# A change to a kernel

A Trainium2 kernel in raw Bass. Each change is traced through the code before it is run; then its result is given, and at the end why.

## The inputs

From the reference program:

~~~python
D_MODEL = 1024
BATCH = 1
SEQ = 256
DEPTH = 1
MIX_WIDTH = D_MODEL
MOBA_HEAD_DIM = 64
MOBA_WIDTH = MIX_WIDTH // 2
MOBA_HEADS = MOBA_WIDTH // MOBA_HEAD_DIM
MOBA_BLOCK = 256
MOBA_TOPK = 3
MOBA_Q_CHUNK = 64
GDN_HEAD_DIM = 128
GDN_WIDTH = MIX_WIDTH - MOBA_WIDTH
GDN_HEADS = GDN_WIDTH // GDN_HEAD_DIM
GDN_CONV = 4
GDN_CHUNK = 64
N_GROUPS = 4
EXPERTS_PER_GROUP = 8
EXPERT_TOPK = 2
EXPERT_FF = D_MODEL // 4
RMS_EPS = 1e-6
IN_SPLITS = (MOBA_WIDTH, MOBA_WIDTH, MOBA_WIDTH, 3 * GDN_WIDTH, GDN_WIDTH, GDN_HEADS, GDN_HEADS)
IN_PROJ_WIDTH = 3 * MOBA_WIDTH + 4 * GDN_WIDTH + 2 * GDN_HEADS
GRID_W = 64
CTX_LEN = 256
HEAD_DIM = 64
A_HEADS = 8
A_KV_HEADS = 2
A_WINDOW = 128
A_BLOCK = 128
B_HEADS = 8
NA_MAX_KH = 8
NA_KW = 16
NA_ROW_BLOCK = 2
A_WIDTH = A_HEADS * HEAD_DIM
A_KV_WIDTH = A_KV_HEADS * HEAD_DIM
B_WIDTH = B_HEADS * HEAD_DIM
MIX_WIDTH_2 = A_WIDTH + B_WIDTH
IN_COLS = A_WIDTH + 2 * A_KV_WIDTH + 3 * B_WIDTH
N_MOD = 6
ROPE_BASE = 10000.0
EPS = 1e-6
def setup_inputs(seed=0):
    out = dict(first_inputs(seed))
    for name, value in second_inputs(seed + 1).items():
        if name != "x":
            out[name + "_2"] = value
    return out
def setup_inputs(seed=0):
    import zlib
    import numpy as np
    out = dict(_drawn_inputs(seed))
    spreads = {}
    factors = {'gdn_norm': 3.549,
     'final_norm': 2.919,
     'b_mod_2': 3.455,
     'norm1_g_2': 6.725,
     'qn_a_2': 8.0,
     'kn_a_2': 8.0,
     'sink_a_2': 8.0,
     'qn_b_2': 8.0,
     'kn_b_2': 8.0,
     'rpb_b_2': 25.646,
     'on_a_2': 13.955,
     'on_b_2': 19.901,
     'norm2_g_2': 3.933}
    for name, (base, spread) in spreads.items():
        noise = np.random.default_rng([zlib.crc32(name.encode()), seed]).standard_normal(out[name].shape)
        drawn = base * np.exp(spread * noise) if base else spread * noise
        out[name] = __import__('jax').numpy.asarray(drawn.astype(out[name].dtype))
    for name, factor in factors.items():
        out[name] = (out[name] * factor).astype(out[name].dtype)
    return out
~~~

## The kernel

This version passes the check below. Parts that the changes do not touch are left out, as marked.

~~~python
from contextlib import ExitStack
import concourse.bass as bass
import numpy as np
from concourse import mybir
F32 = mybir.dt.float32
F32R = mybir.dt.float32r
I32 = mybir.dt.int32
ALU = mybir.AluOpType
ACT = mybir.ActivationFunctionType
AX = mybir.AxisListType.X
P = 128
T = 256
NB = T // P
# ... lines 14 to 20 left out
GH, GD = 4, 128
# ... lines 22 to 31 left out
AH, BH, HD = 8, 8, 64
# ... lines 33 to 46 left out
def constants():
# ... lines 48 to 83 left out
    put("columns", np.where(ok, 0.0, -BIG).reshape(NB, P, T).transpose(1, 0, 2).reshape(P, NB * T))
# ... lines 85 to 102 left out
def two_blocks(nc, consts, where, i, out):
    with ExitStack() as ctx:
        def sb(name, shape, dt=F32):
            return ctx.enter_context(nc.sbuf_tensor(name, shape, dt))
        def sem(name):
            return ctx.enter_context(nc.semaphore(name))
        C = sb("consts", [P, consts.shape[1]])
        def c(name):
            a, n = where[name]
            return C[:, a:a + n]
# ... lines 113 to 159 left out
        Wc = ar(0, NB * GH, HB)
        BTm = ar(17956, 2, NB * GH, HB)
        qk, v_nat, z = ar(4096, 8, T), ar(6144, NB, 512), ar(7168, NB, 512)
        g = ar(8192, GQKV, T)
        convin = ar(11264, GQKV, T + 3)
        bv, DU, PT = ar(11264, NB, GH, P), ar(12288, NB, GH, P), ar(13312, NB, GH, P)
        sq = ar(14372, 8, T)
        Xc, Yc, Y = ar(14372, NB * GH, HB), ar(14884, NB * GH, HB), ar(15396, NB, GH, P)
        BTc, BTx = ar(16420, NB * GH, HB), ar(16932, NB * GH, HB)
        kdec, S1, R = ar(17444, GH, P), ar(17956, GH, P), ar(18468, GH, P)
        o = ar(18980, NB, GH, P)
        mS, mE, mP = ar(20004, 2, 384), ar(20772, 2, 384), ar(21540, 2, 384)
        mixT = ar(22308, 8, T)
        mp = ar(24356, 2, 512)
        rows = ar(25636, P)
        padr = ar(25764, 1024)
        gbc = ar(26788, 2, D)
        xslot = ar(0, 4, SLOT)
        h2, xT = ar(8192, NB, D), ar(20004, KD, T)
        XT = ar(12288, KD, P)
        sg, hid, hidT, CT = ar(13312, FF), ar(13568, FF), ar(13824, FF), ar(14080, NB * P)
        Pd, PdC = ar(14336, NB, EPG, SLOTS), ar(14592, NB, EPG, SLOTS)
        Ysb = ar(14848, 2, 512)
        posall, comball = ar(15872, NB, ROUNDS * NE), ar(16384, NB, ROUNDS * NE)
        ffn_bc, fin_bc = ar(16896, D), ar(17920, D)
        rt = ar(18944, 1024)
        sqc, sqx = ar(8192, NB, D), ar(22180, NB, D)
        hnc, hTc = ar(12288, NB, D), ar(22176, KD, T)
        cA = ar(24224, NB, 256)
        cB = ar(20004, NB, 1024)
        cw, cw_ka = ar(16896, KD, CTX_W), ar(10240, KD, 256)
        first_places = {4: (xjunk[:].rearrange("p a b -> p (a b)"), ar(24480, 1024)), 5: (ar(14848, 1024), ar(15872, 1024)), 6: (ar(20004, 1024), ar(21028, 1024)),
                        7: (ar(13312, 1024), ar(25636, 1024))}
        hTx = ar(0, KD, T)
        E2, PT2 = ar(24740, 4, 512), ar(22052, 4, 512)
        sqo, sqs = ar(4096, 2, 4, P), ar(5120, 4, P)
        oT, h3T = ar(2048, KD, T), ar(0, KD, T)
        hnx = ar(4096, NB, D)
        xgain = ar(24736, NB, D)
        pA = ar(8192, NB, 768)
        pB = ar(9728, NB, 1536)
        keys_a, qaT, keys_b, qbT = ar(15360, 1, 2 * T), ar(15872, 4, T), ar(16896, 4, 2 * T), ar(18944, 4, T)
        kaT, kcaT, kbT, kcbT = keys_a[:, :, 0:T], keys_a[:, :, T:2 * T], keys_b[:, :, 0:T], keys_b[:, :, T:2 * T]
        o_scaled, share_cols, share_rows = ar(5632, 512), ar(12800, AH, HD), ar(13312, 512)
        bias = (ar(6144, BH, T), ar(0, BH, T))
        sq_kca, sq_kcb, sq_rows = ar(16384, NB, 128), ar(15360, NB, 512), ar(14336, NB, 512)
        t0, t1 = ar(12800, 512), ar(13312, 512)
        fhid, fsg = ar(6144, 2, 512), ar(7168, 2, 512)
        tabs = ar(13824, 4, NB, HD)
        grows = ar(17444, NB, 512)
        PSV = [ctx.enter_context(nc.psum_tensor(f"psv{n}", [P, 512], F32)) for n in range(3)]
        PSA = [ctx.enter_context(nc.psum_tensor(f"psa{n}", [P, 512], F32)) for n in range(3)]
        PSX = [ctx.enter_context(nc.psum_tensor(f"psx{n}", [P, 512], F32)) for n in range(2)]
        rpb_pad = nc.dram_tensor("rpb_pad", (BH, 1024), F32, kind="Internal").ap()
        out_sum_ready, out_sum_added = sem("out_sum_ready"), sem("out_sum_added")
        tokens_gained = sem("tokens_gained")
        route_gained, logits_ready = map(sem, ("route_gained", "logits_ready"))
        halves_scaled, parts_squared = sem("halves_scaled"), sem("parts_squared")
# ... lines 218 to 224 stand in the diff
        moe_unit_used, moe_onehots_picked = sem("moe_unit_used"), sem("moe_onehots_picked")
        ctx_landed, ctx_ready, ctx_copied = map(sem, ("ctx_landed", "ctx_ready", "ctx_copied"))
        ctx_a_landed, ctx_a_ready, ctx_a_copied = map(sem, ("ctx_a_landed", "ctx_a_ready", "ctx_a_copied"))
        unit_landed = [sem(f"unit_landed{n}") for n in range(NS)]
        expert_landed = [sem(f"expert_landed{n}") for n in range(MU)]
        first_landed = {n: sem(f"first_landed{n}") for n in first_places}
        squares_done, rows_normed, pad_done, silu_done, conv_done, qk_squares_done, qk_normed = map(
            sem, ("squares_done", "rows_normed", "pad_done", "silu_done", "conv_done", "qk_squares_done", "qk_normed"))
        log_decay_done, decay_rows_done, decay_exp_done, decay_arg_done, decay_done, csil_ready, csil_done, softplus_req, softplus_done = map(
            sem, ("log_decay_done", "decay_rows_done", "decay_exp_done", "decay_arg_done", "decay_done", "csil_ready", "csil_done", "softplus_req",
                  "softplus_done"))
        corner_zeroed, s_swapped = sem("corner_zeroed"), sem("s_swapped")
        level_masked, moba_values_done, moba_values_copied = map(sem, ("level_masked", "moba_values_done", "moba_values_copied"))
        moba_max_done, moba_exp_done, moba_probs_done, delta_out_done, first_block_done = map(
            sem, ("moba_max_done", "moba_exp_done", "moba_probs_done", "delta_out_done", "first_block_done"))
        route_exp_req, route_exp_done, chosen_done, trips_ready = map(
            sem, ("route_exp_req", "route_exp_done", "chosen_done", "trips_ready"))
        moe_onehots_done, moe_tokens_ready, moe_tokens_copied, moe_scatter_ready, moe_scatter_copied, moe_gate_up_done, moe_silu_done, moe_hidden_done, moe_hidden_turned, moe_hidden_copied, moe_down_done, moe_down_copied, moe_sums_ready, moe_sums_added = map(
            sem, ("moe_onehots_done", "moe_tokens_ready", "moe_tokens_copied", "moe_scatter_ready", "moe_scatter_copied", "moe_gate_up_done", "moe_silu_done", "moe_hidden_done", "moe_hidden_turned", "moe_hidden_copied", "moe_down_done",
                  "moe_down_copied", "moe_sums_ready", "moe_sums_added"))
        scores2_done, exps2_done, turned2_done, probs2_copied, heads_squared = map(sem, ("scores2_done", "exps2_done", "turned2_done", "probs2_copied", "heads_squared"))
        upper_done, lower_done, columns_split = map(sem, ("upper_done", "lower_done", "columns_split"))
        gates_projected, gates_copied = sem("gates_projected"), sem("gates_copied")
        in1_upper_done, in1_lower_done = sem("in1_upper_done"), sem("in1_lower_done")
        in2_upper_done, in2_lower_done, in2_unit_used, tokens_upper_done, tokens_split = map(
            sem, ("in2_upper_done", "in2_lower_done", "in2_unit_used", "tokens_upper_done", "tokens_split"))
        last_gate_summed, last_gate_added = sem("last_gate_summed"), sem("last_gate_added")
        rows2_squared, rows2_summed, heads_turned, heads_copied = map(
            sem, ("rows2_squared", "rows2_summed", "heads_turned", "heads_copied"))
        qk2_normed, max2_done, sink_exp_done, values2_done, values2_copied = map(
            sem, ("qk2_normed", "max2_done", "sink_exp_done", "values2_done", "values2_copied"))
        sinks_shifted, shares_ready, heads_scaled, heads_summed = map(
            sem, ("sinks_shifted", "shares_ready", "heads_scaled", "heads_summed"))
        sums2_ready, halves_ready, halves_added = map(sem, ("sums2_ready", "halves_ready", "halves_added"))
        mlp_gate_summed, mlp_up_summed = sem("mlp_gate_summed"), sem("mlp_up_summed")
        mlp_bank_ready, mlp_down_done, mlp_gate_done, mlp_hidden_done, mlp_sum_done, result_done = map(
            sem, ("mlp_bank_ready", "mlp_down_done", "mlp_gate_done", "mlp_hidden_done", "mlp_sum_done", "result_done"))
        ss = col[:, 0:2]
        rstd = col[:, 4:6]
        both_ss, both_rstd = col[:, 0:4], col[:, 4:8]
        gab = col[:, 8:24].rearrange("p (b n) -> p b n", b=NB)
        beta = col[:, 24:32].rearrange("p (b n) -> p b n", b=NB)
        gl = col[:, 32:40].rearrange("p (b n) -> p b n", b=NB)
        Gc = col[:, 40:48].rearrange("p (b n) -> p b n", b=NB)
        gam = col[:, 48:56].rearrange("p (b n) -> p b n", b=NB)
        bgam = col[:, 56:60]
        nbeta = col[:, 60:68].rearrange("p (b n) -> p b n", b=NB)
        kd_arg, kd = col[:, 68:72], col[:, 72:76]
        gt = col[:, 76:100].rearrange("p (n b k) -> p n b k", n=3, b=NB)
        alog = col[:, 100:104]
        mmax = col[:, 104:108]
        msum = col[:, 108:112]
        minv = col[:, 112:116]
        ssg = col[:, 116:124]
        rsg = col[:, 132:140]
        nm2 = col[:, 144:176]
        rs2 = col[:, 176:208]
        den = col[:, 208:240]
# ... lines 283 to 413 left out
        def _(pe):
# ... lines 415 to 952 left out
            def turn_heads(name, src_of, heads):
                nonlocal nt
                pe.wait_ge(qk2_normed, NORMED[name])
                for cp in range(0, len(heads), 2):
# ... lines 957 to 959 left out
                    for m, cc in enumerate(heads[cp:cp + 2]):
# ... lines 961 to 979 left out
            def scores2(p):
                steps = []
                for n in (2 * p, 2 * p + 1):
# ... lines 983 to 985 left out
                    if kind == 1 and h == 0:
                        pe.wait_ge(bias_done, b + 1)
# ... lines 988 to 991 left out
                    else:
                        r0 = HD * (h % 2)
                        st = [(bank[:], qbT[r0:r0 + HD, h // 2, b * P:(b + 1) * P], keys_b[r0:r0 + HD, h // 2, :], True, False)]
                        for m in range(2):
                            i0, o0 = GRID * (m ^ n % 2), GRID * m
                            st.append((bank[o0:o0 + GRID, 0:T], c("flip")[i0:i0 + GRID, i0:i0 + GRID],
                                       bias[b][i0:i0 + GRID, h, :], False, True))
# ... lines 999 to 1163 left out
        def _(sp):
# ... lines 1165 to 1173 left out
            for name, src in (("attn", v("attn_norm").rearrange("l (c p) -> (l c) p", p=P)),
# ... lines 1175 to 1185 left out
                if src.shape[1] == HD:
                    sp.dma_start(rows[r0:r0 + 1, :].rearrange("a (t d) -> a t d", t=2),
                                 src.unsqueeze(1).broadcast_to((1, 2, HD))).then_inc(s_rows, 16)
# ... lines 1189 to 1196 left out
            sp.dma_start(head4[:, 0, :], v("A_log").broadcast_to((P, 4))).then_inc(s_small, 16)
            sp.dma_start(head4[:, 1, :], v("dt_bias").broadcast_to((P, 4))).then_inc(s_small, 16)
            for n, name in enumerate(("qn_a_2", "kn_a_2", "qn_b_2", "kn_b_2")):
                sp.dma_start(qkn[:, n, :], v(name).broadcast_to((P, HD))).then_inc(s_small, 16)
            sp.dma_start(sink[:], v("sink_a_2").broadcast_to((P, AH))).then_inc(s_small, 16)
            for which in range(2):
                c0 = (2 + 3 * which) * D
                sp.dma_start(gbc[:, which, :], v("b_mod_2")[:, c0:c0 + D].broadcast_to((P, D))).then_inc(s_gate, 16)
# ... lines 1205 to 1212 left out
            load_expert_unit(sp, 10, 0)
            stream(NPRE - 4, NPRE)
            sp.wait_ge(delta_out_done, 1)
            load_expert_unit(sp, 8, 0)
            load_expert_unit(sp, 11, 0)
            sp.dma_start(cw_ka, w_in2[:, 512:768].rearrange("(k p) n -> p k n", p=P)).then_inc(ctx_a_landed, 16)
            def ctx_columns(c0):
                return w_in2[:, bass.ds(c0, CTX_W)].rearrange("(k p) n -> p k n", p=P)
            def ring_place_free(n):
                sp.wait_ge(*freed[NPRE - NS + n])
            for n in range(4):
                ring_place_free(n)
                load_expert_unit(sp, n, 0)
            sp.wait_ge(v_ready, at["delta"])
            sp.wait_ge(delta_out_done, 1)
            load_first_place(sp, 5)
            sp.wait_ge(v_ready, at["mod", MOD_LAST - 1])
            sp.wait_ge(s_pad2, 16)
            load_first_place(sp, 4)
            for n in first_places:
                ring_place_free(n)
                load_expert_unit(sp, n, EPG)
            sp.wait_ge(logits_ready, 1)
            load_first_place(sp, 6)
            sp.wait_ge(a_ready, at["context turned"])
            load_first_place(sp, 7)
            def expert_slot_free(n, t):
                if n in (KD + 1, KD + 3):
                    sp.wait_ge(moe_down_done, 2 * t - 1 if n == KD + 1 else 2 * t)
                elif 4 <= n < KD:
                    sp.wait_ge(moe_gate_up_done, t)
                else:
                    sp.wait_ge(moe_unit_used, 3 * t + ({KD: -1, KD + 2: 0}[n] if n >= KD else -2))
            for n in range(MU):
                if n == EPG:
                    sp.dma_start(cw, ctx_columns(CTX_C0 + CTX_W)).then_inc(ctx_landed, 16)
                if n not in first_places:
                    expert_slot_free(n, 1)
                    load_expert_unit(sp, n, EPG)
            sp.wait_ge(trips_ready, 1)
            trips = value_trips(sp)
            first_expert, first_column = sp.alloc_register("first_expert"), sp.alloc_register("first_column")
            with sp.Fori(2, trips) as t:
                sp.reg_mov(first_expert, (t & (PASSES - 1)) * EPG)
                e0 = sp.snap(first_expert, min_val=0, max_val=NE - EPG)
                sp.reg_mov(first_column, (t & (PASSES - 1)) * CTX_W + CTX_C0)
                c0 = sp.snap(first_column, min_val=CTX_C0, max_val=CTX_C0 + (PASSES - 1) * CTX_W)
                for n in range(MU):
                    expert_slot_free(n, t)
                    load_expert_unit(sp, n, e0)
                    if n == EPG:
                        sp.dma_start(cw, ctx_columns(c0)).then_inc(ctx_landed, 16)
            sp.wait_ge(moe_gate_up_done, trips)
            sp.dma_start(cw, ctx_columns(CTX_C0)).then_inc(ctx_landed, 16)
            def bias_rows(b):
                for r2 in range(2):
                    for odd in range(2):
                        src = bass.AP(tensor=rpb_pad.tensor, offset=(7 - 2 * b - r2) * GRID + 1024 * odd,
# ... lines 1271 to 1277 stand in the diff
                if n >= NS:
                    sp.wait_ge(*freed2[n - NS])
                sp.dma_start(slot_view(NPRE + n, ncols, src), src).then_inc(unit_landed[(NPRE + n) % NS], 16)
                if n == NS - 1:
                    sp.wait_ge(moe_sums_added, 4 * trips)
                    bias_rows(0)
                if n == NS:
                    sp.wait_ge(tokens_split, NB)
                    bias_rows(1)
            for m in range(2 * NB):
                b, half = divmod(m, 2)
                sp.wait_ge(result_done, m + 1)
                sp.dma_start(out[0, b * P:(b + 1) * P, half * 512:half * 512 + 512],
                             xres[:, b, half * 512:half * 512 + 512]).then_inc(s_out, 16)
            sp.wait_ge(s_out, 16 * 2 * NB)
        @block.scalar
        def _(act):
            na = 0
            nch = 0
            def link(ins):
                nonlocal nch
                nch += 1
                ins.then_inc(act_chain, 1)
                act.wait_ge(act_chain, nch)
            def a_take():
                nonlocal na
                na += 1
                act.wait_ge(a_ready, na)
                return PSA[(na - 1) % 3]
            v = lambda name: i[name]
            act.dma_start(C[:, 0:FIRST], i["consts"][:, 0:FIRST]).then_inc(s_ident, 16)
            def squares(src, dst):
                for b in range(NB):
                    act.activation(dst[:, b, :], src[:, b, :], ACT.Square, accum_out=ss[:, b:b + 1]).then_inc(squares_done, 1)
            def turned(dst, scale=None, shift=None, pairs=(1, 3)):
                for kp in pairs:
                    bank = a_take()
                    for kk in range(2):
                        k = 2 * kp + kk
                        b_ = bank[:, kk * T:(kk + 1) * T]
                        if scale is None:
                            ins = act.activation(dst[:, k, :], b_, ACT.Copy)
                        elif shift is None:
                            ins = act.activation(dst[:, k, :], b_, ACT.Copy, scale=scale[:, k:k + 1])
                        else:
                            ins = act.activation(dst[:, k, :], b_, ACT.Identity, scale=scale[:, k:k + 1],
                                                 bias=shift[:, k:k + 1])
                    ins.then_inc(a_free, 1)
            for b in range(NB):
                act.wait_ge(s_x[b], 16)
                act.activation(hn[:, b, :], xres[:, b, :], ACT.Square, accum_out=ss[:, b:b + 1]).then_inc(squares_done, 1)
            act.wait_ge(v_free, 1)
            turned(hT, vc[:, ROWS["attn"]:ROWS["attn"] + KD])
            act.wait_ge(a_free, na)
            act.wait_ge(v_free, 3)
            act.activation(row_parts[:, 0], hT, ACT.Copy).then_inc(in1_upper_done, 1)
            def upper1(j):
                n = IN1[j]
# ... lines 1336 to 1381 left out
            for n in range(4):
                bank = a_take()
                act.activation(sq[:, 2 * n:2 * n + 2, :], bank[:].rearrange("p (c t) -> p c t", c=2), ACT.Sqrt,
                               scale=(float(GD) if n < 2 else 1.0),
                               bias=(c("epsq") if n < 2 else c("epsk"))).then_inc(a_free, 1)
            act.wait_ge(softplus_req, 1)
            link(act.activation(gt[:, 1, :, :], gt[:, 1, :, :], ACT.Exp, scale=-1.0))
            act.activation(gt[:, 1, :, :], gt[:, 1, :, :], ACT.Ln, bias=c("ones")[:, 0:1])
# ... lines 1390 to 1443 left out
            def moba_exp(h):
# ... lines 1445 to 1447 left out
                for b in range(NB):
                    s0, n = b * P, (b + 1) * P
                    ins = act.activation(mE[:, h % 2, s0:s0 + n], mS[:, h % 2, s0:s0 + n], ACT.Exp,
                                         bias=mmax[:, 2 * (h % 2) + b:2 * (h % 2) + b + 1],
# ... lines 1452 to 1468 left out
            act.dma_start(ffn_bc, v("ffn_norm").broadcast_to((P, D))).then_inc(s_ffn_bc, 16)
# ... lines 1470 to 1478 left out
            act.dma_start(fin_bc, v("final_norm").unsqueeze(0).broadcast_to((P, D))).then_inc(s_fin_bc, 16)
# ... lines 1480 to 1492 left out
            act.wait_ge(s_pad2, 16)
# ... lines 1494 to 1546 left out
            def turned_block(dst, b, scale, shift=None):
                bank = a_take()
                for kk in range(4):
# ... lines 1550 to 1553 left out
                    else:
                        ins = act.activation(d_, b_, ACT.Identity, scale=scale[:, k:k + 1], bias=shift[:, k:k + 1])
# ... lines 1556 to 1634 left out
            def exps2(n):
# ... lines 1636 to 1639 left out
                act.activation(E2[:, n % 4, :], SB[n % 4][:], ACT.Exp, bias=nm2[:, stat(n):stat(n) + 1],
# ... lines 1641 to 1692 left out
        def _(dve):
# ... lines 1694 to 1736 left out
            def heads(v, n=GH):
                return v.rearrange("p (h j) -> p h j", h=n)
            def spread(v, n):
                return v.unsqueeze(2).broadcast_to((P, v.shape[1], n))
# ... lines 1741 to 1783 left out
            dtb = head4[:, 1, :].unsqueeze(1).broadcast_to((P, NB, 4))
# ... lines 1785 to 1788 left out
            vec.tensor_tensor(wr[:], wr[:], vc[:, ROWS["ffn"]:ROWS["ffn"] + KD].unsqueeze(2).broadcast_to((P, KD, NR)),
# ... lines 1790 to 1801 left out
            vec.scalar_tensor_tensor(gl[:], gt[:, 0], -1.0, alog.unsqueeze(1).broadcast_to((P, NB, 4)),
# ... lines 1803 to 1821 left out
            def mod_cols(n):
# ... lines 1823 to 1828 left out
                else:
                    vec.tensor_tensor(modT[:, 4 * n:4 * n + 4, :], bank[:, 0:8].rearrange("p (k r) -> p k r", k=4),
                                      bcol[:, 4 * n:4 * n + 4].unsqueeze(2).broadcast_to((P, 4, 2)),
                                      ALU.add).then_inc(v_free, 1)
            for b in range(NB):
                bank = v_take()
                if b == 0:
                    dve.wait_ge(log_decay_done, 2)
                    last = heads(bank[:])[:, :, P - 1]
# ... lines 1838 to 1846 left out
            for b in range(NB):
                bank = v_take()
                vec.tensor_tensor(bv[:, b], heads(bank[:]), spread(beta[:, b, :], P), ALU.mult).then_inc(v_free, 1)
            bank = v_take()
            dve.wait_ge(decay_exp_done, 2)
            vec.tensor_tensor(kdec[:], heads(bank[:]), spread(kd, P), ALU.mult).then_inc(v_free, 1)
            dve.wait_ge(decay_done, 1)
            for b in range(NB):
                bank = v_take()
                for dst, r0, c0 in ((BTc, 0, 0), (BTc, HB, HB), (BTx, 0, HB)):
                    ins = vec.tensor_tensor(dst[r0:r0 + HB, b * GH:(b + 1) * GH, :], heads(bank[:])[r0:r0 + HB, :, c0:c0 + HB],
# ... lines 1858 to 1860 left out
                vec.tensor_tensor(PT[:, b], heads(bank[:]), DU[:, b], ALU.mult).then_inc(v_free, 1)
            def level_w(n):
                outs = [v_take()[:, 0:4 * HB].rearrange("p (k j) -> p k j", k=4) for _ in range(2)]
                scale = nbeta.rearrange("p b n -> p (b n)")
                if n == LEVELS - 1:
                    for odd in range(2):
                        def every_second(v):
                            return v.rearrange("p (k two) -> p two k", two=2)[:, odd]
                        by = every_second(scale)[HB:P].unsqueeze(2).broadcast_to((HB, 4, HB))
# ... lines 1870 to 1920 left out
            vec.tensor_copy(u[:, 0], heads(bank[:])).then_inc(v_free, 1)
            bank = v_take()
            vec.tensor_copy(S1[:], heads(bank[:])).then_inc(v_free, 1)
            bank = v_take()
            vec.tensor_copy(o[:, 0], heads(bank[:])).then_inc(v_free, 1)
# ... lines 1926 to 1932 left out
            vec.tensor_tensor(o[:, 1], heads(bank[:]), spread(gam[:, 1, :], P), ALU.mult).then_inc(v_free, 1)
            bank = v_take()
            vec.tensor_copy(u[:, 1], heads(bank[:])).then_inc(v_free, 1)
# ... lines 1936 to 1938 left out
            vec.tensor_tensor(o[:, 1], o[:, 1], heads(bank[:]), ALU.add).then_inc(v_free, 1)
# ... lines 1940 to 2000 left out
            def over(v, n):
                return v.unsqueeze(2).broadcast_to((P, NB, n))
# ... lines 2003 to 2019 left out
            for b in range(NB):
                ins = vec.scalar_tensor_tensor(picked[:, b], gw[:, b].unsqueeze(2).broadcast_to((P, NG, EG)), gmw[:, b:b + 1],
# ... lines 2022 to 2039 left out
            g4 = goh.unsqueeze(3).broadcast_to((P, NB, NG, EG))
            vec.tensor_tensor(sel[:], g4, s8.unsqueeze(2).broadcast_to((P, NB, NG, EG)), ALU.mult).then_inc(chosen_done, 1)
            dve.wait_ge(power_done, ROUTE_POWER)
            for b in range(NB):
                vec.scalar_tensor_tensor(ex[:, b, 0:NG], logits[:, b, 0:NG], gm[:, b:b + 1],
                                         rstd[:, b:b + 1].broadcast_to((P, NG)), ALU.subtract, ALU.mult)
# ... lines 2046 to 2052 left out
            slots = c("slots").rearrange("p (e s) -> p e s", e=EPG).unsqueeze(1).broadcast_to((P, NB, EPG, SLOTS))
            for b in range(NB):
                ins = vec.scalar_tensor_tensor(Pd[:, b], pos[:, b, 0:EPG].unsqueeze(2).broadcast_to((P, EPG, SLOTS)), -1.0,
# ... lines 2056 to 2074 left out
            link(vec.tensor_tensor(comb[:], g4, wi.unsqueeze(2).broadcast_to((P, NB, NG, EG)), ALU.mult))
            combs = comb.rearrange("p b g e -> p b (g e)")
            mG, mHT, mSc = PSV[1], PSV[2], (PSX[1], PSV[0])
            def onehots(t, ready):
                now = posall[:, :, bass.ds(t * EPG, EPG)].unsqueeze(3).broadcast_to((P, NB, EPG, SLOTS))
                dve.wait_ge(moe_scatter_ready, ready)
                vec.tensor_tensor(Pd[:], now, slots, ALU.is_equal).then_inc(moe_onehots_picked, 1)
            def weighted(v, t):
                dve.wait_ge(moe_onehots_picked, t + 1)
                vec.tensor_tensor(PdC[:], v.unsqueeze(3).broadcast_to((P, NB, EPG, SLOTS)), Pd[:],
# ... lines 2085 to 2109 left out
            dve.wait_ge(s_pad2, 16)
# ... lines 2111 to 2128 left out
                onehots(following, t + 1)
                sums(t)
            dve.wait_ge(moe_sums_added, 4 * trips)
            def turned_block(dst, b, scale, shift=None):
                bank = v_take()
                for k in range(4):
                    d_, b_ = dst[:, k, b * P:(b + 1) * P], bank[:, k * P:(k + 1) * P]
                    if shift is None:
                        ins = vec.tensor_scalar(d_, b_, scale[:, k:k + 1], None, ALU.mult)
                    else:
                        ins = vec.tensor_scalar(d_, b_, scale[:, k:k + 1], shift[:, k:k + 1], ALU.mult, ALU.add)
                ins.then_inc(v_free, 1)
            dve.wait_ge(parts_squared, 4 * trips)
            halves = part_ss.rearrange("p (k h b) -> p k h b", k=2, h=2)
            link(vec.tensor_tensor(both_ss.rearrange("p (k b) -> p k b", k=2), halves[:, :, 0, :], halves[:, :, 1, :], ALU.add))
            link(vec.tensor_scalar(both_rstd[:, 0:2], both_ss[:, 0:2], EPS, None, ALU.add))
            vec.scalar_tensor_tensor(both_rstd[:, 2:4], both_rstd[:, 0:2], EPS, both_ss[:, 2:4],
                                     ALU.mult, ALU.add).then_inc(power_req, 1)
            nrs += 1
            dve.wait_ge(power_done, nrs)
            for b in range(NB):
                vec.tensor_scalar(hnx[:, b, :], xgain[:, b, :], both_rstd[:, 2 + b:3 + b], None, ALU.mult).then_inc(rows_normed, 1)
            for b in range(NB):
                turned_block(hTx, b, modA[:, 0, :], modT[:, 0:KD, 0])
            def lower2(n):
                dve.wait_ge(in2_upper_done, n)
                vec.tensor_tensor(ring_lower[:, (NPRE + n) % NS, :], slot_of(NPRE + n), in2_place(n)[:],
                                  ALU.subtract).then_inc(in2_lower_done, 1)
            def head_sums(name, srcs):
                nonlocal nrs
                first, nh = NORM_AT[name]
                for b, src in enumerate(srcs):
                    dve.wait_ge(rows2_squared, SQUARED[name] + b)
                    n = 2 * nh // len(srcs)
                    vec.tensor_reduce(ssn[:, first + b * n:first + (b + 1) * n], src, AX, ALU.add).then_inc(rows2_summed, 1)
                dve.wait_ge(rows2_summed, SQUARED[name] + len(srcs) - 1)
                a_, n = norm_cols(name)
                vec.tensor_scalar(rsn[:, a_:a_ + n], ssn[:, a_:a_ + n], 1.0 / HD, EPS, ALU.mult, ALU.add).then_inc(power_req, 1)
                nrs += 1
                at["power", name] = nrs
            def by_heads(v, nh):
                return v.rearrange("p (h d) -> p h d", h=nh)
            def head_scale(name, views, gain=None):
                first, nh = NORM_AT[name]
                dve.wait_ge(power_done, at["power", name])
                for b in range(NB):
                    xv = by_heads(views[b], nh)
                    ins = vec.tensor_tensor(xv, xv, spread(rsn[:, first + b * nh:first + (b + 1) * nh], HD), ALU.mult)
                    if gain is not None:
                        link(ins)
                        tt, ta = by_heads(t0[:, 0:nh * HD], nh), by_heads(t1[:, 0:nh * HD], nh)
                        vec.tensor_tensor(tt, xv, tabs[:, 2 * gain, b, :].unsqueeze(1).broadcast_to((P, nh, HD)), ALU.mult)
                        for u_ in range(2):
                            for w_ in range(2):
                                a_, o_ = 32 * u_ + 16 * w_, 32 * u_ + 16 * (1 - w_)
                                sn = tabs[:, 2 * gain + 1, b, a_:a_ + 16].unsqueeze(1).broadcast_to((P, nh, 16))
                                ins = vec.tensor_tensor(ta[:, :, a_:a_ + 16], xv[:, :, o_:o_ + 16], sn, ALU.mult)
                        link(ins)
                        ins = vec.tensor_tensor(xv, tt, ta, ALU.add)
# ... lines 2188 to 2193 stand in the diff
                                  ALU.subtract).then_inc(tokens_split, 1)
            lower2(1)
            columns_out(PSX[1], 0, trips)
            lower2(2)
            lower2(3)
            head_sums("kca", [sq_kca.rearrange("p b (h d) -> p (b h) d", h=2)])
            head_sums("kcb", [sq_kcb.rearrange("p b (h d) -> p (b h) d", h=8)])
            for b in range(NB):
                vec.tensor_scalar(xres[:, b, :], xgain[:, b, :], both_rstd[:, b:b + 1], None,
                                  ALU.mult).then_inc(first_block_done, 1)
            dve.wait_ge(first_block_done, NB)
            head_sums("ka", [sq_rows.rearrange("p b (h d) -> p b h d", d=HD)[:, :, 0:2, :]])
            lower2(4)
            dve.wait_ge(v_free, nv)
            dve.wait_ge(in2_unit_used, 1)
            vec.tensor_scalar(qnb_col, vc[:, ROWS["qnb"]:ROWS["qnb"] + 1], 0.125, None, ALU.mult)
            for n in range(2):
                gain, by = qkn[:, n, :], (0.125, 1.0)[n]
                vec.scalar_tensor_tensor(tabs[:, 2 * n], c("cos").rearrange("p (b d) -> p b d", b=NB), by,
                                         gain.unsqueeze(1).broadcast_to((P, NB, HD)), ALU.mult, ALU.mult)
                for w_ in range(2):
                    def part(v_, w__):
                        return v_.rearrange("p (u w s) -> p u w s", u=2, w=2)[:, :, w__, :]
                    for b in range(NB):
                        ins = vec.scalar_tensor_tensor(part(tabs[:, 2 * n + 1, b, :], w_),
                                                       part(c("sin")[:, b * HD:(b + 1) * HD], w_), by,
                                                       part(gain, 1 - w_), ALU.mult, ALU.mult)
            link(ins)
            head_scale("kca", [cA[:, b, 0:128] for b in range(NB)])
            head_scale("kcb", [cB[:, b, 0:512] for b in range(NB)])
            lower2(5)
# ... lines 2225 to 2230 stand in the diff
            head_sums("kb", [by_heads(sq_rows[:, b, :], 8) for b in range(NB)])
            lower2(8)
# ... lines 2233 to 2238 stand in the diff
                vec.tensor_tensor(gv, gv, PSX[1][:], ALU.add).then_inc(last_gate_added, 1)
            def shift_sinks(k):
                dve.wait_ge(max2_done, 8 * k + 8)
                vec.tensor_tensor(den[:, stats_of(k)], sink[:], nm2[:, stats_of(k)], ALU.add).then_inc(sinks_shifted, 1)
            def shares(k):
                dve.wait_ge(exps2_done, 8 * k + 8)
                total = rs2[:, stats_of(k)]
                if k % 2 == 0:
                    dve.wait_ge(sink_exp_done, k // 2 + 1)
                    link(vec.tensor_tensor(total, total, den[:, stats_of(k)], ALU.add))
                link(vec.reciprocal(total, total))
                if k >= 1:
                    dve.wait_ge(turned2_done, shares_at(k - 1) + 1)
                vec.tensor_copy(share_cols, total.unsqueeze(2).broadcast_to((P, AH, HD))).then_inc(shares_ready, 1)
            def outputs(k):
                b, kind = divmod(k, 2)
                dve.wait_ge(values2_done, 8 * k + 8)
                dve.wait_ge(probs2_copied, shares_at(k) + 1)
                vec.tensor_tensor(o_scaled, PSX[k % 2][:], share_rows, ALU.mult).then_inc(heads_scaled, 1)
                dve.wait_ge(heads_scaled, k + 1)
                for cc in range(4):
                    row = ROWS["on_a"] + 4 * kind + cc
                    ins = vec.tensor_scalar(oT[:, 4 * kind + cc, b * P:(b + 1) * P], o_scaled[:, cc * P:(cc + 1) * P],
                                            vc[:, row:row + 1], None, ALU.mult)
                ins.then_inc(values2_copied, 1)
            def head_sums2(k):
                dve.wait_ge(heads_squared, k + 1)
                vec.tensor_reduce(sqs[:, k, :], sqo[:, k % 2, :, :].rearrange("p c t -> p t c"), AX,
                                  ALU.add).then_inc(heads_summed, 1)
            def head_norm(b):
                nonlocal nrs
                dve.wait_ge(sums2_ready, 3 + b)
                nrs += 1
                assert nrs == HEAD_POWERS[b]
                vec.tensor_scalar(rs5[:, 2 * b:2 * b + 2], PSX[0][:, 4 * b:4 * b + 4].rearrange("p (k c) -> p k c", c=2)[:, :, 0],
                                  1.0 / 512, EPS, ALU.mult, ALU.add).then_inc(power_req, 1)
            def lower(q):
                dve.wait_ge(upper_done, q + 1)
                kind, n = mlp[q]
                hi, lo = (unit_parts[q % 3][:, m, :] for m in range(2))
                vec.tensor_tensor(lo, slot_of(NPRE + at["mlp"] + 3 * n + kind), hi, ALU.subtract).then_inc(lower_done, 1)
            def max2(p):
                for n in (2 * p, 2 * p + 1):
                    b, kind, h = tiles2[n]
                    dve.wait_ge(scores2_done, n + 1)
                    bank, j = at["SB"][n % 4], stat(n)
                    if kind == 0:
                        far = bank[:, (1 - b) * P:(2 - b) * P]
                        link(vec.tensor_tensor(far, far, c("window")[:, b * P:(b + 1) * P], ALU.add))
                        link(vec.tensor_reduce(mxt[:, n % 2:n % 2 + 1], bank[:], AX, ALU.max))
                        vec.tensor_scalar(nm2[:, j:j + 1], mxt[:, n % 2:n % 2 + 1], sink[:, h:h + 1], -1.0,
                                          ALU.max, ALU.mult).then_inc(max2_done, 1)
                    else:
                        vec.tensor_reduce(nm2[:, j:j + 1], bank[:], AX, ALU.max, negate=True).then_inc(max2_done, 1)
            for p in range(NT // 2 + 4):
                if p < NT // 2:
                    max2(p)
                    if p % 8 == 3:
                        shift_sinks(p // 4)
# ... lines 2298 to 2358 left out
                for fc in range(2):
                    dve.wait_ge(mlp_bank_ready, 4 * n + 3 + fc)
                    summed(fhid[:, n % 2, fc * T:(fc + 1) * T], GU[fc][1]).then_inc(mlp_up_summed, 1)
                dve.wait_ge(mlp_up_summed, 2 * n + 2)
                dve.wait_ge(mlp_gate_done, 2 * n + 2)
                if n >= 2:
                    dve.wait_ge(mlp_down_done, n - 1)
                link(vec.tensor_tensor(fhid[:, n % 2, :], fsg[:, n % 2, :], fhid[:, n % 2, :], ALU.mult))
                hi, lo = hid_parts[:, n % 2, 0, :], hid_parts[:, n % 2, 1, :]
                link(vec.tensor_copy(hi, fhid[:, n % 2, :]))
                vec.tensor_tensor(lo, fhid[:, n % 2, :], hi, ALU.subtract).then_inc(mlp_hidden_done, 1)
                for q in behind[1:]:
                    lower(q)
            acc = (PSX[0], PSX[1], at["ffn"][0][0], at["ffn"][1][0])
            for m in range(2 * NB):
                b, half = divmod(m, 2)
                tm = (t0, t1)[m % 2]
                dve.wait_ge(mlp_sum_done, m + 1)
                if m >= 2:
                    dve.wait_ge(result_done, m - 1)
                xv = xres[:, b, half * 512:half * 512 + 512]
                link(vec.tensor_tensor(tm, acc[m][:], gbc[:, 1, half * 512:half * 512 + 512], ALU.mult))
                vec.tensor_tensor(xv, xv, tm, ALU.add).then_inc(result_done, 1)
        @block.gpsimd
        def _(pool):
            nrs = 0
            pl = nc.gpsimd
            def power(dst):
                nonlocal nrs
                nrs += 1
                pool.wait_ge(power_req, nrs)
                pl.tensor_tensor(dst, dst, c("neghalf")[:, 0:dst.shape[1]], ALU.pow).then_inc(power_done, 1)
            pl.memset(csil[:], 0.0).then_inc(csil_ready, 1)
            pl.memset(convin[:, :, 0:TAPS - 1], 0.0).then_inc(pad_done, 1)
            pl.memset(padr[0:BH, :], 0.0).then_inc(s_pad0, 1)
            pool.wait_ge(s_ident, 16)
            power(rstd)
            pool.wait_ge(s_pad0, 1)
            pool.dma_start(padr[0:BH, 48:48 + 15 * 64].rearrange("h (r c) -> h r c", c=64)[:, :, 0:31],
                           i["rpb_b_2"].rearrange("l h r c -> (l h) r c")).then_inc(s_pad1, 16)
            pool.wait_ge(s_pad1, 16)
            pool.dma_start(rpb_pad, padr[0:BH, :]).then_inc(s_pad2, 16)
            pool.wait_ge(s_const, 16)
            for n in range(LEVELS - 1):
                if n == 0:
                    pool.wait_ge(v_free, at["BT"])
                if n >= 2:
                    pool.wait_ge(v_ready, at["W", n - 2])
                pl.tensor_tensor(BTm[:, n % 2], BTc[:], c(f"level{n}").unsqueeze(1).broadcast_to((P, NB * GH, HB)),
                                 ALU.mult).then_inc(level_masked, 1)
            pool.wait_ge(level_masked, LEVELS - 1)
            pl.memset(Y[HB:P].rearrange("p b h j -> p (b h) j")[:, :, 0:HB], 0.0).then_inc(corner_zeroed, 1)
            pool.wait_ge(corner_zeroed, 1)
            power(rsg)
            power(rs5[:, 0:2])
            power(rstd)
            power(both_rstd)
            for name in ("kca", "kcb", "ka", "qa", "kb", "qb"):
# ... lines 2417 to 2426 stand in the diff
_INS = ['x', 'attn_norm', 'w_in', 'conv_w', 'A_log', 'dt_bias', 'gdn_norm', 'w_out', 'ffn_norm', 'w_group',
        'w_router', 'w_gate', 'w_up', 'w_down', 'final_norm', 'c_2', 'ctx_2', 'c_ctx_2', 'w_mod_2', 'b_mod_2',
        'norm1_g_2', 'w_in_2', 'qn_a_2', 'kn_a_2', 'sink_a_2', 'qn_b_2', 'kn_b_2', 'rpb_b_2', 'on_a_2', 'on_b_2',
        'w_out_2', 'norm2_g_2', 'w_gate_2', 'w_up_2', 'w_down_2']
def kernel(**inputs):
    import concourse.bacc as _bacc
    from concourse.bass_utils import run_bass_kernel_spmd as _run
    nc = _bacc.Bacc("TRN2", target_bir_lowering=False, num_devices=1)
    consts, where = constants()
    arrays, aps = {}, {}
    for name in _INS + ["consts"]:
        a = consts if name == "consts" else np.ascontiguousarray(inputs[name])
        arrays[f"in_{name}_dram"] = a
        aps[name] = nc.dram_tensor(f"in_{name}_dram", a.shape, mybir.dt.from_np(a.dtype), kind="ExternalInput").ap()
    out = nc.dram_tensor("out_dram", (1, T, D), F32, kind="ExternalOutput").ap()
    two_blocks(nc, consts, where, aps, out)
    r = _run(nc, [arrays], core_ids=[0])
    return r.results[0]["out_dram"]
~~~

## The check

Each version is built for the chip and then run in the instruction-level simulator with its race detector on. The run must end, and the outputs must be finite and agree with the reference within bounds. A version can fail by a data race, a semaphore race, a deadlock, NaN or inf, wrong values, a read of memory that it has not written, or a refusal by the build. The simulator fills memory that was never written with NaN and refuses most reads of bytes that still belong to an earlier tile. The race detector takes semaphore waits and drains, with what follows from them, as order. Queue order serves between TensorE's matmuls and transposes, except in the row-tile case below; on another engine it does not order a compute instruction's write after an earlier compute instruction's read, whatever the distance. It also counts as data races, when nothing orders them, two engines on one PSUM bank and 32-partition quadrant, reads included; two matmuls from different row tiles of one tiling mode into one bank and quadrant; and two Pool instructions in which different Q7 cores both read or both write the same 16 partitions, the cores being counted from each operand's start partition. A wait on an engine's compute instruction covers its earlier compute instructions. Most reads of SBUF or PSUM bytes last written under another tensor's name are refused, padding included.

## Change 1, to the kernel above

~~~diff
--- before.py
+++ after.py
@@ -218,7 +218,8 @@
         s_ident, s_const, s_gain, s_gate, s_rows, s_small, s_wr = map(sem, ("s_ident", "s_const", "s_gain", "s_gate", "s_rows", "s_small", "s_wr"))
         s_x = [sem(f"s_x{b}") for b in range(NB)]
         s_ctx, s_fin_bc, s_ffn_bc, s_out = map(sem, ("s_ctx", "s_fin_bc", "s_ffn_bc", "s_out"))
-        s_pad0, s_pad1, s_pad2, s_bias_rows, bias_done = map(sem, ("s_pad0", "s_pad1", "s_pad2", "s_bias_rows", "bias_done"))
+        s_pad0, s_pad1, s_pad2, bias_done = map(sem, ("s_pad0", "s_pad1", "s_pad2", "bias_done"))
+        s_bias_rows = [sem(f"s_bias_rows{b}") for b in range(NB)]
         v_ready, v_free, a_ready, a_free = map(sem, ("v_ready", "v_free", "a_ready", "a_free"))
         mod_ready, mod_copied = sem("mod_ready"), sem("mod_copied")
         power_req, power_done, dve_chain, act_chain = map(sem, ("power_req", "power_done", "dve_chain", "act_chain"))
@@ -1271,7 +1272,7 @@
                                       ap=[[1, GRID], [2048, BH // 2], [1, T]])
                         p0 = GRID * (r2 ^ odd)
                         heads = bias[b][p0:p0 + GRID].rearrange("p (m v) t -> p v m t", v=2)[:, odd]
-                        sp.dma_start(heads, src).then_inc(s_bias_rows, 16)
+                        sp.dma_start(heads, src).then_inc(s_bias_rows[b], 16)
             for n, (ncols, src) in enumerate(post):
                 if n - NS >= len(freed2):
                     return
@@ -2188,6 +2189,10 @@
                         if b == 0:
                             link(ins)
                 ins.then_inc(qk2_normed, 1)
+            def mask_bias(b):
+                mask = c("columns")[:, b * T:(b + 1) * T].unsqueeze(1).broadcast_to((P, BH, T))
+                dve.wait_ge(s_bias_rows[b], 64)
+                vec.tensor_tensor(bias[b], bias[b], mask, ALU.add).then_inc(bias_done, 1)
             for b in range(NB):
                 dve.wait_ge(tokens_upper_done, b + 1)
                 vec.tensor_tensor(token_parts[:, 1, b], hTx[:, :, b * P:(b + 1) * P], token_parts[:, 0, b],
@@ -2225,6 +2230,7 @@
             head_scale("ka", [pA[:, b, 512:640] for b in range(NB)], 1)
             lower2(6)
             head_sums("qa", [by_heads(sq_rows[:, b, :], 8) for b in range(NB)])
+            mask_bias(0)
             lower2(7)
             dve.wait_ge(qk2_normed, NORMED["ka"])
             head_scale("qa", [pA[:, b, 0:512] for b in range(NB)], 0)
@@ -2233,6 +2239,7 @@
             head_scale("kb", [pB[:, b, 512:1024] for b in range(NB)])
             head_sums("qb", [by_heads(sq_rows[:, b, :], 8) for b in range(NB)])
             head_scale("qb", [pB[:, b, 0:512] for b in range(NB)])
+            mask_bias(1)
             def last_gate():
                 dve.wait_ge(last_gate_summed, 1)
                 gv = gbc[:, 1, 512:1024]
@@ -2417,10 +2424,6 @@
                 first, n = norm_cols(name)
                 power(rsn[:, first:first + n])
             for b in range(NB):
-                mask = c("columns")[:, b * T:(b + 1) * T].unsqueeze(1).broadcast_to((P, BH, T))
-                pool.wait_ge(s_bias_rows, 64 * (b + 1))
-                pl.tensor_tensor(bias[b], bias[b], mask, ALU.add).then_inc(bias_done, 1)
-            for b in range(NB):
                 power(rs5[:, 2 * b:2 * b + 2])
             for b in range(NB):
                 power(rstd[:, b:b + 1])
~~~

### Trace

1. The hunks.
- Hunk 1: `s_bias_rows` becomes a list of NB = 2 semaphores, one more than before.
- Hunk 2: the four DMAs of `bias_rows(b)` increment `s_bias_rows[b]`.
- Hunk 3: new VectorE helper `mask_bias(b)`. It waits `s_bias_rows[b] >= 64`, reads `bias[b]` and `c("columns")`, writes `bias[b]` in place and increments `bias_done`.
- Hunk 4: `mask_bias(0)` between `head_sums("qa", ...)` and `lower2(7)`.
- Hunk 5: `mask_bias(1)` after `head_scale("qb", ...)`.
- Hunk 6: the Pool loop with `pool.wait_ge(s_bias_rows, 64 * (b + 1))` and the same add is removed.

2. Semaphore counts. `bias_rows(b)` loops r2 = 0, 1 and odd = 0, 1: four DMAs of 16, total 64 on `s_bias_rows[b]`. It is called once per b, at `n == NS - 1` and `n == NS`. The wait of 64 is the full count, and the Trainium skill, "DMA: Bandwidth & Descriptors", states that only the full count means all data has landed. No other DMA can fill either count. The printed lines show no further use of the old single name. The total number of semaphores cannot be formed from the print, and it grows by one.

3. `bias_done`. TensorE waits `pe.wait_ge(bias_done, b + 1)` at `kind == 1 and h == 0`. Increments now come from VectorE alone: 1 from `mask_bias(0)`, 2 from `mask_bias(1)`. Could the second arrive first? The Trainium skill, "PSUM — Partial Sum Buffer", gives the VectorE queue as strict FIFO, and the check states that a wait on an engine's compute instruction covers its earlier compute instructions. Value 1 names block 0 and value 2 covers both.

4. Operands. `bias[b]` is [128, 8, 256] fp32 in SBUF. `mask` is [128, 256], unsqueezed and broadcast to (P, BH, T) = (128, 8, 256). Both inputs start at partition 0, so they share a quadrant. There is no PSUM operand. The in-place output covers exactly its input. The same broadcast form on the middle axis is legal for this engine as two SBUF streams, within the two tensor inputs VectorE has.

5. Who wrote the bytes. With `ar(offset, ...)` in elements, `bias[0]` is 6144..8192 and `bias[1]` is 0..2048. The partitions: p0 = GRID·(r2 ^ odd) gives 0, 64, 64, 0 for (r2, odd) = (0,0), (0,1), (1,0), (1,1), taking GRID as 64 (its definition is left out; `48 + 15 * 64` and the two halves agree with it). Even heads get partitions 0..63 from (0,0) and 64..127 from (1,0); odd heads get 64..127 from (0,1) and 0..63 from (1,1). Every element is written before the read, through the same arena view.

6. The constant. Pool had `pool.wait_ge(s_const, 16)` before its read of `columns`. Does VectorE have that order? Its own wait would lie in lines left out. The printed chain suffices: Pool waits on `s_const` before `power(both_rstd)`, which increments `power_done`, and VectorE runs `dve.wait_ge(power_done, nrs)` ahead of both new calls. The order follows through that wait.

7. Can `mask_bias(0)` block for ever? SP issues `bias_rows(0)` after post units 0..NS-1, which have no `freed2` wait since `n >= NS` is false, and after `sp.wait_ge(moe_sums_added, 4 * trips)`. VectorE itself passes `dve.wait_ge(moe_sums_added, 4 * trips)` well before the call. The earlier SP waits, such as `moe_gate_up_done >= trips`, belong to the expert phase or to work before it. Nothing SP needs comes after `lower2(7)`.

8. Can `mask_bias(1)` block? SP needs `freed2[0]` and `tokens_split >= 2`. `tokens_split` is raised by VectorE just before `lower2(1)`. `freed2` is defined in lines left out. The `n == NS` iteration exists in the passing code, since Pool waited for 128 there. In that code Pool's wait stood after all six `power(rsn...)` calls, which need only VectorE's `head_sums`. Is `freed2[0]` met without anything after `head_scale("qb")`? The printed ring is indexed `(NPRE + n) % NS`, with `first_places` at 4..7, and VectorE runs `lower2(8)`, reading `slot_of(NPRE + 8)`, before `head_scale("kb")`. If NS is 8, post unit 8 has landed by then, so `freed2[0]` is already met. For another NS, `freed2[0]` frees the slot of post unit 0, and `dve.wait_ge(in2_unit_used, 1)` before `lower2(5)` shows the first unit used by then. No cycle shows.

9. Other users of 6144..8192. `hnx = ar(4096, NB, D)` ends at 4096 + 2048 = 6144, and `pA` starts at 8192, so neither overlaps. `o_scaled` spans 5632..6144. The earlier owner is `xslot = ar(0, 4, SLOT)` of the expert phase, ordered against the DMA by the unchanged `moe_sums_added` wait. The later owners `fhid` and `fsg` (6144..8192) are written in the MLP phase. `fhid` is written after `dve.wait_ge(mlp_bank_ready, ...)`, a TensorE signal that follows TensorE's wait on `bias_done`. The writer of `fsg` is left out.

10. Other users of 0..2048. `hTx` lives there. The DMA into `bias[1]` still waits on `tokens_split >= NB`, which covers VectorE's reads of `hTx` and, through `tokens_upper_done`, the upper split. `mask_bias(1)` follows that DMA, so it inherits the order. `h3T = ar(0, KD, T)` is written after attention, behind TensorE's `bias_done >= 2` wait and the signals that follow it.

11. Neighbours on VectorE. Before `mask_bias(0)`: `head_sums("qa")` touches `sq_rows`, `ssn`, `rsn`. After it: `lower2(7)` touches `ring_lower`, a ring slot and `in2_place(7)`. Does `in2_place` alias `bias[0]`? Its definition is left out. The DMA into `bias[0]` is issued before these splits with no wait on them, so an alias would already collide with that unchanged DMA; the arena list shows no such view at 6144. Before `mask_bias(1)`: `head_scale("qb")` works on `pB` at 9728..12800. After it: `max2(0)` reads PSUM and `window`. No shared bytes. The new instruction carries one increment, on `bias_done`, and leaves the `link` count alone.

12. What left with the Pool block: the waits on `s_bias_rows` at 64 and 128. The later `power(rs5[:, 2 * b:2 * b + 2])` and `power(rstd[:, b:b + 1])` lose them. Each still waits on `power_req`, raised on VectorE after both masks, so those powers still follow the bias DMAs. The `nrs` counts are unchanged because the block never called `power`. Values are the same fp32 add, done once per block.

13. Weighing. The counts match at 64 each, `bias_done` has a single ordered source, and the regions are disjoint from their neighbours. The riskiest new access is the in-place add on `bias[0]`, now earlier in time; `dve.wait_ge(s_bias_rows[b], 64)` closes its read and `pe.wait_ge(bias_done, b + 1)` closes its consumer. The remaining exposure is the `freed2[0]` wait ahead of `bias_rows(1)`, which step 8 places before `mask_bias(1)`. The version is expected to pass.

Verdict before the run: it passes the check (chance of passing: 88 in 100).

### Result

The version passed the check. It also gave the right result on a Trainium2 chip.

## Why change 1 passed

A near version failed with a semaphore race:

~~~text
SemaphoreRace: DVE (I-6476) waits for semaphore $123 s_bias_rows >= 64, which can be met by SP (I-4626) (incremented it to 16), SP (I-4627) (incremented it to 32), SP (I-4628) (incremented it to 48), SP (I-4629) (incremented it to 64) and also by SP (I-4633) (incremented it to 80), SP (I-4634) (incremented it to 96), SP (I-4635) (incremented it to 112), SP (I-4636) (incremented it to 128): on hardware the wait may pass after either.
~~~

From that version to this one:

~~~diff
--- before.py
+++ after.py
@@ -219,5 +219,6 @@
         s_x = [sem(f"s_x{b}") for b in range(NB)]
         s_ctx, s_fin_bc, s_ffn_bc, s_out = map(sem, ("s_ctx", "s_fin_bc", "s_ffn_bc", "s_out"))
-        s_pad0, s_pad1, s_pad2, s_bias_rows, bias_done = map(sem, ("s_pad0", "s_pad1", "s_pad2", "s_bias_rows", "bias_done"))
+        s_pad0, s_pad1, s_pad2, bias_done = map(sem, ("s_pad0", "s_pad1", "s_pad2", "bias_done"))
+        s_bias_rows = [sem(f"s_bias_rows{b}") for b in range(NB)]
         v_ready, v_free, a_ready, a_free = map(sem, ("v_ready", "v_free", "a_ready", "a_free"))
         mod_ready, mod_copied = sem("mod_ready"), sem("mod_copied")
@@ -1272,5 +1273,5 @@
                         p0 = GRID * (r2 ^ odd)
                         heads = bias[b][p0:p0 + GRID].rearrange("p (m v) t -> p v m t", v=2)[:, odd]
-                        sp.dma_start(heads, src).then_inc(s_bias_rows, 16)
+                        sp.dma_start(heads, src).then_inc(s_bias_rows[b], 16)
             for n, (ncols, src) in enumerate(post):
                 if n - NS >= len(freed2):
@@ -2191,5 +2192,5 @@
             def mask_bias(b):
                 mask = c("columns")[:, b * T:(b + 1) * T].unsqueeze(1).broadcast_to((P, BH, T))
-                dve.wait_ge(s_bias_rows, 64 * (b + 1))
+                dve.wait_ge(s_bias_rows[b], 64)
                 vec.tensor_tensor(bias[b], bias[b], mask, ALU.add).then_inc(bias_done, 1)
             for b in range(NB):
~~~

The change holds because each block of bias rows has its own semaphore. `bias_rows(b)` issues four DMAs of 16 each on `s_bias_rows[b]`, and `dve.wait_ge(s_bias_rows[b], 64)` asks for all of that count, which no other DMA feeds.

The near version kept one semaphore and waited for `64 * (b + 1)`. The message shows DVE (I-6476) waiting for 64, reachable by I-4626 to I-4629 and also by I-4633 to I-4636, likely `bias_rows(0)` and `bias_rows(1)`. SP gates `bias_rows(1)` on `freed2[0]` and `sp.wait_ge(tokens_split, NB)`. VectorE raises `tokens_split` before `mask_bias(0)`, and the message implies that `freed2[0]` does not order the second group behind the wait, or behind the first group's increments, either. All eight DMAs can be in flight, so increments of block 1 can fill the 64 while part of `bias[0]` is stale.

The rule comes from the Trainium skill, "DMA: Bandwidth & Descriptors": with two DMAs in flight on one semaphore, the later one's early completions can fill the count, so each in-flight buffer needs its own. The message agrees.

The original kernel had the same shared wait on Pool. It stood after the six `power(rsn...)` calls and passed the check; the printed lines do not show why the detector accepted the shared count there. `mask_bias(0)` stands earlier, before `lower2(7)`.

The trace in hindsight. Step 2 decided it: four DMAs of 16 give 64 on `s_bias_rows[b]`, with no other DMA feeding that count. It did not ask why the shared semaphore had passed on Pool.

Several steps rested on left-out lines: step 5 took `GRID` as 64, step 8 guessed at `NS` and `freed2[0]`, step 9 lacked the writer of `fsg`, step 10 the writer of `h3T`, and step 11 the definition of `in2_place`.

The pass settles, for the check, that `mask_bias(1)` closes no cycle with `freed2[0]`, that the build accepts the added semaphore, and that no unordered access to `bias[b]` was reported. The separate chip run gave the right result.

To carry over. When a wait on a DMA semaphore moves to another engine or an earlier point, list every DMA that increments that semaphore and check whether a later group can be in flight at the new point. A wait for a partial total is safe if the later group is ordered after it or after the increments that it counts; a semaphore per buffer, waited to its full count, avoids the question.
